# A change to a kernel

A Trainium2 kernel in Tile. Each change is traced through the code before it is run; then its result is given, and at the end why.

## The reference

~~~python
import jax, jax.numpy as jnp
from jax import lax
import numpy as np
D_MODEL = 1024
BATCH = 1
SEQ = 1024
DEPTH = 2
DEC_BATCH = 1
DEC_SEQ = 64
PAST_LEN = 256
CHUNK = 64
N_MIXERS = 2
N_POOL = (DEPTH + 1) // 2
N_HGRN = DEPTH // 2
POOL_WINDOWS = (2, 4, 8, 16)
POOL_GROUPS = len(POOL_WINDOWS)
POOL_GW = D_MODEL // POOL_GROUPS
POOL_CACHE = min(max(POOL_WINDOWS) - 1, PAST_LEN)
HG_HEAD_DIM = 128
HG_HEADS = D_MODEL // HG_HEAD_DIM
D_FF = 2816
CONV_W = 3
EPS = 1e-6
kernel_name = 'pool_hgrn2_convffn_stream_step'
F32 = jnp.float32
def rmsnorm(x, g):
    xf = x.astype(F32)
    y = xf * lax.rsqrt(jnp.mean(xf * xf, axis=-1, keepdims=True) + EPS)
    return (y * g.astype(F32)).astype(x.dtype)
def pool_mix(h, hist, pos0, w, scale):
    L = h.shape[1]
    P = hist.shape[1]
    ext = jnp.concatenate([hist.astype(h.dtype), h], axis=1)
    c = jnp.pad(jnp.cumsum(ext.astype(F32), axis=1), ((0, 0), (1, 0), (0, 0)))
    end = jnp.arange(L) + P + 1
    pos = jnp.arange(L) + pos0
    outs = []
    for g, win in enumerate(POOL_WINDOWS):
        sl = slice(g * POOL_GW, (g + 1) * POOL_GW)
        cg = c[..., sl]
        lo = jnp.maximum(end - win, 0)
        wsum = cg[:, P + 1:] - jnp.take(cg, lo, axis=1)
        div = jnp.minimum(win, pos + 1).astype(F32)
        d = wsum / div[None, :, None] - h[..., sl].astype(F32)
        outs.append(jnp.einsum('bld,de->ble', d.astype(h.dtype), w[g]))
    y = jnp.concatenate(outs, axis=-1) * scale
    return y, ext[:, -POOL_CACHE:]
def hgrn_chunk(S, inp):
    q, k, v, g = inp
    C = q.shape[2]
    b = jnp.cumsum(g, axis=2)
    causal = jnp.tril(jnp.ones((C, C), dtype=bool))
    diff = b[:, :, :, None, :] - b[:, :, None, :, :]
    decay = jnp.exp(jnp.where(causal[None, None, :, :, None], diff, -jnp.inf))
    A = jnp.einsum('bhtk,bhsk,bhtsk->bhts', q, k, decay)
    o = jnp.einsum('bhtk,bhkv->bhtv', q * jnp.exp(b), S) + jnp.einsum('bhts,bhsv->bhtv', A, v)
    bC = b[:, :, -1:, :]
    S_new = jnp.exp(bC[:, :, 0, :])[..., None] * S + jnp.einsum('bhsk,bhsv->bhkv', k * jnp.exp(bC - b), v)
    return S_new, o
def hgrn_mix(h, S0, w_in, lb, gn, w_out):
    B, L, _ = h.shape
    proj = jnp.einsum('bld,de->ble', h, w_in).astype(F32)
    zq, zf, zi, zg = jnp.split(proj, 4, axis=-1)
    lbf = lb.astype(F32)
    q = jax.nn.silu(zq)
    log_f = jnp.logaddexp(jnp.log(lbf), jnp.log1p(-lbf) + jax.nn.log_sigmoid(zf))
    k = (1.0 - lbf) * jax.nn.sigmoid(-zf)
    C = CHUNK if L % CHUNK == 0 else L
    nc = L // C
    def to_chunks(a):
        return a.reshape(B, nc, C, HG_HEADS, HG_HEAD_DIM).transpose(1, 0, 3, 2, 4)
    S_fin, o = lax.scan(hgrn_chunk, S0.astype(F32), (to_chunks(q), to_chunks(k), to_chunks(zi), to_chunks(log_f)))
    o = o.transpose(1, 0, 3, 2, 4).reshape(B, L, HG_HEADS, HG_HEAD_DIM)
    o = o * lax.rsqrt(jnp.mean(o * o, axis=-1, keepdims=True) + EPS) * gn.astype(F32).reshape(HG_HEADS, HG_HEAD_DIM)
    o = o.reshape(B, L, D_MODEL) * jax.nn.silu(zg)
    y = jnp.einsum('bld,de->ble', o.astype(h.dtype), w_out)
    return y, S_fin
def conv_ffn(h, hist, w_up, cw, cb, w_down):
    L = h.shape[1]
    up = jnp.einsum('bld,df->blf', h, w_up)
    gate_pre, val = jnp.split(up, 2, axis=-1)
    ext = jnp.concatenate([hist.astype(up.dtype), gate_pre], axis=1)
    conv = cb
    for j in range(CONV_W):
        conv = conv + cw[j] * ext[:, j:j + L]
    hid = jax.nn.silu(conv.astype(F32)) * val.astype(F32)
    y = jnp.einsum('blf,fd->bld', hid.astype(h.dtype), w_down)
    return y, ext[:, -(CONV_W - 1):]
def trunk(x, pool_hist, hgrn_S, conv_hist, pos0, lb_all, norm_mix_g, pool_w, pool_scale, hgrn_w_in,
          hgrn_norm_g, hgrn_w_out, norm_ffn_g, ffn_w_up, ffn_conv_w, ffn_conv_b, ffn_w_down, norm_out_g):
    new_pool, new_hgrn, new_conv = [], [], []
    for i in range(DEPTH):
        hn = rmsnorm(x, norm_mix_g[i])
        j = i // N_MIXERS
        if i % N_MIXERS == 0:
            y, st = pool_mix(hn, pool_hist[j], pos0, pool_w[j], pool_scale[j])
            new_pool.append(st)
        else:
            y, st = hgrn_mix(hn, hgrn_S[j], hgrn_w_in[j], lb_all[i], hgrn_norm_g[j], hgrn_w_out[j])
            new_hgrn.append(st)
        x = x + y.astype(x.dtype)
        hn = rmsnorm(x, norm_ffn_g[i])
        y, cs = conv_ffn(hn, conv_hist[i], ffn_w_up[i], ffn_conv_w[i], ffn_conv_b[i], ffn_w_down[i])
        new_conv.append(cs)
        x = x + y.astype(x.dtype)
    x = rmsnorm(x, norm_out_g)
    return x, jnp.stack(new_pool), jnp.stack(new_hgrn), jnp.stack(new_conv)
def setup_inputs(seed: int = 0) -> dict:
    key = jax.random.key(seed)
    ks = jax.random.split(key, 18)
    n = jax.random.normal
    D, F = D_MODEL, D_FF
    return {
        'x_prompt': n(ks[0], (BATCH, SEQ, D), F32),
        'x_sample': n(ks[1], (DEC_BATCH, DEC_SEQ, D), F32),
        'state_pool': n(ks[2], (N_POOL, DEC_BATCH, POOL_CACHE, D), F32),
        'state_hgrn': 0.5 * n(ks[3], (N_HGRN, DEC_BATCH, HG_HEADS, HG_HEAD_DIM, HG_HEAD_DIM), F32),
        'state_ffn_conv': n(ks[4], (DEPTH, DEC_BATCH, CONV_W - 1, F), F32),
        'norm_mix_g': 1.0 + 0.02 * n(ks[5], (DEPTH, D), F32),
        'pool_w': n(ks[6], (N_POOL, POOL_GROUPS, POOL_GW, POOL_GW), F32) * POOL_GW ** -0.5,
        'pool_scale': 1.0 + 0.1 * n(ks[7], (N_POOL, D), F32),
        'hgrn_w_in': n(ks[8], (N_HGRN, D, 4 * D), F32) * D ** -0.5,
        'hgrn_lb_logits': 0.1 * n(ks[9], (DEPTH, D), F32),
        'hgrn_norm_g': 1.0 + 0.02 * n(ks[10], (N_HGRN, D), F32),
        'hgrn_w_out': n(ks[11], (N_HGRN, D, D), F32) * D ** -0.5,
        'norm_ffn_g': 1.0 + 0.02 * n(ks[12], (DEPTH, D), F32),
        'ffn_w_up': n(ks[13], (DEPTH, D, 2 * F), F32) * D ** -0.5,
        'ffn_conv_w': n(ks[14], (DEPTH, CONV_W, F), F32) * CONV_W ** -0.5,
        'ffn_conv_b': 0.01 * n(ks[15], (DEPTH, F), F32),
        'ffn_w_down': n(ks[16], (DEPTH, F, D), F32) * F ** -0.5,
        'norm_out_g': 1.0 + 0.02 * n(ks[17], (D,), F32),
    }
def reference(x_prompt, x_sample, state_pool, state_hgrn, state_ffn_conv, norm_mix_g, pool_w, pool_scale,
              hgrn_w_in, hgrn_lb_logits, hgrn_norm_g, hgrn_w_out, norm_ffn_g, ffn_w_up, ffn_conv_w,
              ffn_conv_b, ffn_w_down, norm_out_g):
    sm = jax.nn.softmax(hgrn_lb_logits.astype(F32), axis=0)
    lb_all = jnp.cumsum(sm, axis=0) - sm[0]
    weights = (norm_mix_g, pool_w, pool_scale, hgrn_w_in, hgrn_norm_g, hgrn_w_out, norm_ffn_g,
               ffn_w_up, ffn_conv_w, ffn_conv_b, ffn_w_down, norm_out_g)
    Bp = x_prompt.shape[0]
    p_pool = [jnp.zeros((Bp, 0, D_MODEL), x_prompt.dtype) for _ in range(N_POOL)]
    p_hgrn = [jnp.zeros((Bp, HG_HEADS, HG_HEAD_DIM, HG_HEAD_DIM), F32) for _ in range(N_HGRN)]
    p_conv = [jnp.zeros((Bp, CONV_W - 1, D_FF), x_prompt.dtype) for _ in range(DEPTH)]
    y_prompt, pool_p, hgrn_p, conv_p = trunk(x_prompt, p_pool, p_hgrn, p_conv, 0, lb_all, *weights)
    s_pool = [state_pool[j] for j in range(N_POOL)]
    s_hgrn = [state_hgrn[j] for j in range(N_HGRN)]
    s_conv = [state_ffn_conv[i] for i in range(DEPTH)]
    y_sample, pool_s, hgrn_s, conv_s = trunk(x_sample, s_pool, s_hgrn, s_conv, PAST_LEN, lb_all, *weights)
    return (y_prompt, y_sample, pool_p, pool_s, hgrn_p, hgrn_s, conv_p, conv_s)
_drawn_inputs = setup_inputs
def setup_inputs(seed=0):
    import zlib
    import numpy as np
    out = dict(_drawn_inputs(seed))
    spreads = {}
    factors = {'hgrn_norm_g': 7.268, 'ffn_conv_b': 8.0, 'norm_out_g': 2.871}
    for name, (base, spread) in spreads.items():
        noise = np.random.default_rng([zlib.crc32(name.encode()), seed]).standard_normal(out[name].shape)
        drawn = base * np.exp(spread * noise) if base else spread * noise
        out[name] = __import__('jax').numpy.asarray(drawn.astype(out[name].dtype))
    for name, factor in factors.items():
        out[name] = (out[name] * factor).astype(out[name].dtype)
    return out
~~~

## The kernel

This version passes the check below. Parts that the changes do not touch are left out, as marked.

~~~python
from contextlib import ExitStack
import numpy as np
import concourse.bass as bass
import concourse.tile as tile
from concourse import mybir
from concourse._compat import with_exitstack
F32 = mybir.dt.float32
F32R = mybir.dt.float32r
I32 = mybir.dt.int32
U8 = mybir.dt.uint8
AF = mybir.ActivationFunctionType
ALU = mybir.AluOpType
AX = mybir.AxisListType
P = 128
D = 1024
ND = 8
NF = 22
H = 8
EPS = 1e-6
LAT_LEVEL, LAT_COPY, LAT_STATE, LAT_RMS, LAT_START, LAT_DIAG, LAT_LAST = 3.21, 1.44, 1.7, 8.95, 0.77, 1.94, 1.54
LAT_OG = (5.59, 2.06)
L_HID, L_PD = 8.5, 0.01
L_TOK, L_WR = (1.84, 7.56, 15.25), (0.5, 6.74, 6.97)
T_FILL = 6.3
N_SUM = (3.73, 5.0, 7.29, 3.53)
N_RSTD = (5.22, 6.22, 6.06, 6.57)
N_LATER = (4.0, 6.0)
N_STEP = (0.6, 1.62, 1.34, 0.0)
N_END = (-7.13, -6.74, -4.0, 0.0)
L_MIX = (1.4, 3.0)
NK = 3
MW = 3 * P // 2
SEQ = 1024
NS = 64
CH = [(0, 384, 0), (384, 384, 0), (768, 256, 64)]
NCOL = [a + b for _, a, b in CH]
NMAX = 384
TW = 96
HW_ = D // 2
NR, NR_G = 8, 4
NRAW = 5
SLOT = NMAX + 4
WINS = (2, 4, 8, 16)
PG_MIX0, PG_MIX1, PG_FFN0, PG_FFN1, PG_OUT, PG_PSC, PG_GN, PG_L0, PG_L1 = (8 * i for i in range(9))
PG_CW = 72
PG_CB = PG_CW + 2 * 3 * NF
PG_HIST = PG_CB + 2 * NF
PG_N = PG_HIST + 2 * 2 * NF
@with_exitstack
def trunk_kernel(ctx: ExitStack, tc: tile.TileContext, xtok, xs_tok, hist_tok, xf, par, gmix, pw, winm, ident_in,
                 masks_in, w_up, w_dn, w_in, w_out, s0, y_out, npool, nhg, nconv):
    nc = tc.nc
    PSUM = bass.MemoryType.PSUM
    cons = ctx.enter_context(tc.tile_pool(name="cons", bufs=1))
    xp = ctx.enter_context(tc.tile_pool(name="xp", bufs=1))
    hnp = ctx.enter_context(tc.tile_pool(name="hnp", bufs=1))
    rawp = ctx.enter_context(tc.tile_pool(name="rawp", bufs=NRAW))
    wp = ctx.enter_context(tc.tile_pool(name="wp", bufs=1))
    wk = ctx.enter_context(tc.tile_pool(name="wk", bufs=1))
    tiny = ctx.enter_context(tc.tile_pool(name="tiny", bufs=2))
    shared = ctx.enter_context(tc.tile_pool(name="shared", bufs=1))
    ROOM = {"w0": 4 * HW_, "w1": 4 * HW_, "q0": 2 * NMAX, "q1": 2 * NMAX, "S": 4 * P, "x": NMAX}
    ROOM.update((f"{a}{i}", NMAX) for a in ("f", "k", "gt", "vt") for i in range(2))
    def room(nm, tag, w=None, dt=F32):
        return shared.tile([P, w or ROOM[tag]], dt, name=nm, tag=tag, bufs=1)
    uses = {}
    def turn(tag, n):
        uses[tag] = uses.get(tag, -1) + 1
        return uses[tag] % n
    pA = ctx.enter_context(tc.tile_pool(name="pA", bufs=3, space=PSUM))
    pB = ctx.enter_context(tc.tile_pool(name="pB", bufs=5, space=PSUM))
    def bankA(nm):
        return pA.tile([P, 512], F32, name=nm, tag="A")
    def bankB(nm):
        return pB.tile([P, 512], F32, name=nm, tag="B")
    queue = []
    loaded = {}
    places = {}
    free = [(i, False) for i in range(NR)]
    extra_w = []
    def load_ready(most=None):
        while queue and (most is None or len(loaded) < most):
            ph, key, make = queue[0]
            own = [p for p in free if p[1]] if ph == "g" and key[:2] not in (("out", H - 2), ("out", H - 1)) else []
            p = own[0] if own else next((p for p in free if not p[1]), None)
            if p is None:
                return
            free.remove(p)
            queue.pop(0)
            places[key] = p
            i, extra = p
            nm = "_".join(str(k) for k in key)
            if extra:
                hi, lo = (extra_w[i // 2][:, (i % 2 * 2 + b) * HW_:(i % 2 * 2 + b + 1) * HW_] for b in range(2))
            else:
                hi = wp.tile([P, HW_], F32R, name=f"whi{nm}", tag=f"whi{i}", bufs=1)
                lo = wp.tile([P, HW_], F32R, name=f"wlo{nm}", tag=f"wlo{i}", bufs=1)
            src = make(nm)
            nc.scalar.copy(hi, src)
            nc.gpsimd.tensor_tensor(lo, src, hi.bitcast(F32), op=ALU.subtract)
            loaded[key] = (hi, lo)
    def raw_block(nm, src, i):
        raw = rawp.tile([P, HW_], F32, name=f"raw{nm}", tag="raw")
        nc.sync.dma_start(raw, src[:, i * HW_:(i + 1) * HW_])
        return raw
    def q_unit(ph, key, src, halves=(0, 1)):
        for i in halves:
            queue.append((ph, key + (i,), lambda nm, i=i: raw_block(nm, src, i)))
    PARTS = {"a11": (0,), "a12": (1,), "a21": (2,), "a22": (3,), "a5": (0, 1, ALU.add), "a2": (2, 3, ALU.add),
             "a1": (0, 3, ALU.add), "a7": (1, 3, ALU.subtract), "a6": (2, 0, ALU.subtract)}
    def q_mix(key, gate, val, part):
        bs = PARTS[part]
        def make(nm):
            t = [raw_block(f"{nm}_{b}", (gate, val)[b // 2], b % 2) for b in bs[:2]]
            if len(t) > 1:
                nc.vector.tensor_tensor(t[0], t[0], t[1], op=bs[2])
            return t[0]
        queue.append(("f", key + (part,), make))
    def drop(*keys):
        for k in keys:
            p = places.pop(k)
            free.append(p)
        load_ready()
    def both(*key):
        return key + (0,), key + (1,)
    def get(key):
        return loaded[key]
    def unit(key, o):
        return loaded[key + (o // HW_,)], slice(o % HW_, o % HW_ + P)
    def need(*keys):
        while any(k not in loaded for k in keys):
            yield 0.0, 0.5
    def mm3(ps, w, wsl, a_hi, a_lo, first, last, more=False):
        nc.tensor.matmul(ps, w[0][:, wsl], a_hi, start=first, stop=False, skip_group_check=more)
        nc.tensor.matmul(ps, w[0][:, wsl], a_lo, start=False, stop=False, skip_group_check=more)
        nc.tensor.matmul(ps, w[1][:, wsl], a_hi, start=False, stop=last, skip_group_check=more)
    def split(hi, lo, src, lo_eng):
        nc.scalar.copy(hi, src)
        lo_eng.tensor_tensor(lo, src, hi.bitcast(F32), op=ALU.subtract)
    groups = [[2 * i, 2 * i + 1] for i in range(11)]
    PLAIN = ("a11", "a12", "a21", "a22")
    def ffn_units(l):
        def mixes(j, parts, x=""):
            for p in parts:
                q_mix(("up" + x, l, j), w_up[l, j], w_up[l, NF + j], p)
        def dn(js):
            for i in range(2):
                for j in js:
                    q_unit("f", ("dn", l, j), w_dn[l, j], (i,))
        for gi, (j0, j1) in enumerate(groups):
            if gi == 0:
                for j in (j0, j1):
# ... lines 153 to 178 left out
    ffn_units(1)
    tasks = []
    class Task:
        def __init__(self, make, prio, deps=(), tail=0.0):
            self.make, self.prio, self.deps, self.tail = make, prio, list(deps), tail
            self.gen, self.ready, self.done, self.value = None, 0.0, None, None
            tasks.append(self)
        def when(self):
            t = self.ready
            for d, lag in self.deps:
                if d.done is None:
                    return None
                t = max(t, d.done + lag)
            return t
    def fill(t):
        n = int(t / 0.22)
        if n > 0:
            ps = bankB("fill")
            for _ in range(n):
                nc.tensor.matmul(ps[:, :P], warm, warm, start=True, stop=True)
    def run(now, now_max):
        cnt=0
        while tasks:
            cnt+=1
            if cnt>60000:
                import inspect
                msg=[(t.prio,t.done,t.gen and t.gen.gi_frame and (t.gen.gi_code.co_name,t.gen.gi_frame.f_lineno, t.gen.gi_yieldfrom and (t.gen.gi_yieldfrom.gi_code.co_name,t.gen.gi_yieldfrom.gi_frame.f_locals.get('t'),t.gen.gi_yieldfrom.gi_frame.f_lineno, t.gen.gi_yieldfrom.gi_yieldfrom and str(t.gen.gi_yieldfrom.gi_yieldfrom.gi_frame.f_locals)[:200]))) for t in tasks if t.when() is not None]
                raise RuntimeError(str((now,msg,free,places,[q[1] for q in queue[:3]])))
            best = soon = None
            for t in tasks:
                w = t.when()
                if w is None:
                    continue
                if w <= now and (best is None or t.prio < best.prio):
                    best = t
                if soon is None or w < soon[0]:
                    soon = (w, t)
            if best is None:
                fill(min(soon[0] - now, now_max - now))
                now, best = soon
            if best.gen is None:
                best.gen = best.make()
            try:
                cost, lag = next(best.gen)
                now += cost
                best.ready = now + lag
            except StopIteration as e:
                best.value, best.done = e.value, now + best.tail
                tasks.remove(best)
    def mmc(n, passes=1):
        return passes * (n / 2.4 + 2.5) / 1e3
    ident = cons.tile([P, P], F32, name="ident")
    warm = cons.tile([P, P], F32, name="warm")
    nc.vector.memset(warm, 1.0)
    act0 = tiny.tile([P, 4], F32, name="act0", tag="ss")
    nc.vector.memset(act0, 0.0)
    nc.scalar.activation(act0, act0, AF.Exp)
    prm = cons.tile([P, PG_N], F32, name="prm")
    ncv = [cons.tile([P, NF, 4], F32, name=f"ncv{l}") for l in range(2)]
    x = [xp.tile([P, ND, NCOL[c]], F32, name=f"x{c}") for c in range(3)]
    hn_hi = [hnp.tile([P, ND, NCOL[c]], F32R, name=f"hnhi{c}") for c in range(3)]
    hn_lo = [hnp.tile([P, ND, NCOL[c]], F32R, name=f"hnlo{c}") for c in range(3)]
    quarter = [tuple(a[i % 2][:, i // 2 * 4:i // 2 * 4 + 4, :] for a in (hn_hi, hn_lo)) for i in range(4)]
    mix = {(t, k): (h[:, k, :], lo[:, k, :]) for t, (h, lo) in zip("2345", quarter) for k in range(4)}
    mixed = set()
    ROWS = [[("w0", 0), ("w0", 2), ("w1", 0), ("w1", 2), ("w0", 1), ("w0", 3), ("w1", 1), ("w1", 3)],
            [("q0", 0), ("q0", 1), ("k0", 0), ("gt0", 0), ("w0", 4), ("x", 0), ("w1", 4), ("f0", 0)]]
    T1 = [("q1", 0), ("q1", 1), ("f1", 0), ("k1", 0), ("gt1", 0), ("vt1", 0), ("S", 0), ("vt0", 0)]
    T76 = [[("w0", i) for i in range(4)], [("w0", 4), ("q0", 0), ("q0", 1), ("x", 0)],
           [("w1", i) for i in range(4)], [("w1", 4), ("f0", 0), ("k0", 0), ("gt0", 0)]]
    held = {}
    def piece(what, tag, i, dt):
        if held.get(tag, (None,))[0] != what:
            held[tag] = what, room(f"{what}{tag}", tag, None, dt)
        return held[tag][1][:, i * NMAX:(i + 1) * NMAX]
    def row(l, c, d):
        return piece(f"row{l}", *ROWS[c][d], F32)
    def slot(nm, tag, bufs=1, dt=F32, w=SLOT):
        return wk.tile([P, w], dt, name=nm, tag=tag, bufs=bufs)
    def col(base, i):
        return prm[:, base + i:base + i + 1]
    def rstd(ss, nb, nm):
        t = tiny.tile([P, 3, 4], F32, name=f"nt_{nm}", tag="newton")
# ... lines 262 to 274 left out
    def blocks(c):
        n = NCOL[c]
        return [(b * P, min(P, n - b * P)) for b in range((n + P - 1) // P)]
    last_proj = []
    def norm(c, gbase, nm, kind):
        final = kind == 3
        n = NCOL[c]
        tags = ("ge", 3, "cv", 3) if kind == 2 else ("e", 2, "v", 2)
        acc = [slot(f"acc{i}_{nm}", *tags[:2]) for i in range(2)]
        for d in range(ND):
            a = acc[d % 2][:, :n]
            if d < 2:
                nc.scalar.activation(a, x[c][:, d, :], AF.Square)
            else:
                sq = slot(f"sq_{nm}{d}", *tags[2:])
                last = nc.scalar.activation(sq[:, :n], x[c][:, d, :], AF.Square)
                (nc.vector if kind == 0 or final and c == 2 or d % 2 else nc.gpsimd).tensor_tensor(a, a, sq[:, :n], op=ALU.add)
        if final:
            with tc.issue_after(last.ins):
                for d in range(ND):
                    nc.scalar.activation(x[c][:, d, :], x[c][:, d, :], AF.Copy, scale=col(gbase, d))
        yield 0.0, N_SUM[kind] + N_LATER[0] * (kind == 1 and c > 0)
        a0, acc = acc
        nc.vector.tensor_tensor(acc[:, :n], acc[:, :n], a0[:, :n], op=ALU.add)
        acc = acc[:, :n]
        pt = bankB(f"nps_{nm}")
        blk = blocks(c)
        for i, (o, w) in enumerate(blk):
            nc.tensor.transpose(pt[:w, i * P:(i + 1) * P], acc[:, o:o + w], ident)
        ss = tiny.tile([P, 4], F32, name=f"ss_{nm}", tag="ss")
        full = sum(1 for _, w in blk if w == P)
        if full < len(blk):
            nc.vector.memset(ss[:, :len(blk)], 1.0)
        nc.vector.tensor_reduce(ss[:, :full], pt[:, :full * P].rearrange("p (b f) -> p b f", f=P), axis=AX.X, op=ALU.add)
        for i, (o, w) in enumerate(blk):
            if w < P:
                nc.vector.tensor_reduce(ss[:w, i:i + 1], pt[:w, i * P:(i + 1) * P], axis=AX.X, op=ALU.add)
        r = rstd((ss[:, :len(blk)], D), len(blk), nm)
        yield 0.11 * len(blk), N_RSTD[kind] + N_LATER[1] * (kind == 1 and c > 0)
        pr = bankB(f"nr_{nm}")
        for i, (o, w) in enumerate(blk):
            nc.tensor.transpose(pr[:, o:o + w], r[:w, i:i + 1].to_broadcast([w, P]), ident[:w, :w])
        if kind == 0 and c < 2:
            nc.scalar.copy(piece("r0", *T1[6 + c], F32), pr[:, :n])
        if final:
            rs = slot(f"r_{nm}", "cv", 3)
            nc.scalar.copy(rs[:, :n], pr[:, :n])
        while kind == 2 and c < 2 and not last_proj:
            yield 0.0, 0.2
        for d in range(ND):
            if final:
                on_pool = c < 2 or d in (2, 5)
                eng, r_ = (nc.gpsimd, rs) if on_pool else (nc.vector, pr)
                eng.tensor_tensor(x[c][:, d, :], x[c][:, d, :], r_[:, :n], op=ALU.mult)
                if c < 2 and d % 2 or c == 2 and (d % 2 == 0 or d == ND - 1):
                    d0 = d - (0 < d and (c < 2 or d % 2 == 0))
                    nc.sync.dma_start(y_out[c][:, d0:d + 1, :], x[c][:, d0:d + 1, :])
            else:
                t = row(1, c, d) if kind == 2 and c < 2 else slot(f"hn_{nm}{d}", "cv", 3)
                last = nc.vector.scalar_tensor_tensor(t[:, :n], x[c][:, d, :], col(gbase, d), pr[:, :n], op0=ALU.mult, op1=ALU.mult)
                split(hn_hi[c][:, d, :], hn_lo[c][:, d, :], t[:, :n], (nc.vector, nc.gpsimd)[d % 2 or kind == 2])
                if d < ND - 1:
                    yield 0.0, N_STEP[kind]
        return last.ins
    def sums(l, gbase, after, used):
        if l == 0:
            for c in range(2):
                for d in range(ND):
                    with tc.issue_after(after.value):
                        nc.vector.scalar_tensor_tensor(row(0, c, d), x[c][:, d, :], col(gbase, d), piece("r0", *T1[6 + c], F32), op0=ALU.mult, op1=ALU.mult)
        for t in "413":
            while t in "43" and used["43".index(t)].done is None:
                yield 0.0, 0.5
            for k in range(4):
                a, b, op = {"4": (row(l, 0, k + 4), row(l, 0, k), ALU.subtract), "1": (row(l, 0, k), row(l, 1, k + 4), ALU.add),
                            "3": (row(l, 1, k), row(l, 1, k + 4), ALU.subtract)}[t]
                with tc.issue_after(after.value):
                    m = slot(f"sum{l}{t}{k}", "ev"[k % 2], 2)[:, :NMAX]
                    nc.vector.tensor_tensor(m, a, b, op=op)
                    if t == "1":
                        mix[t, k] = tuple(piece(f"mix{l}", *T1[2 * k + i], F32R) for i in range(2))
                    split(*mix[t, k], m, nc.gpsimd)
                yield 0.0, L_MIX[0]
            mixed.add((l, t))
        for k in (0, 2):
            ms = []
            for i in range(2):
                for u in range(2):
                    ms.append(slot(f"sum{l}{'76'[u]}{k + i}", *(("cv", 3), ("hr", 2))[u])[:, :NMAX])
                    a, b = (row(l, 0, k + i + 4), row(l, 1, k + i + 4)) if u == 0 else (row(l, 0, k + i), row(l, 1, k + i))
                    nc.vector.tensor_tensor(ms[-1], a, b, op=ALU.add)
            yield 0.0, L_MIX[1]
            for i in range(2):
                for u in range(2):
                    mix["76"[u], k + i] = tuple(piece(f"mix{l}", *T76[k + i][2 * u + v], F32R) for v in range(2))
                    split(*mix["76"[u], k + i], ms[2 * i + u], nc.gpsimd)
                yield 0.0, L_MIX[1]
        mixed.update(((l, "7"), (l, "6")))
    lbt = cons.tile([P, 6, ND], F32, name="lbt")
    def lower_bound():
        lg = prm[:, PG_L0:PG_L0 + 16].rearrange("p (a b) -> p a b", a=2)
        nc.vector.tensor_tensor(lbt[:, 0], lg[:, 0], lg[:, 1], op=ALU.max)
        nc.vector.tensor_tensor(lbt[:, 1], lg[:, 0], lbt[:, 0], op=ALU.subtract)
        nc.vector.tensor_tensor(lbt[:, 2], lg[:, 1], lbt[:, 0], op=ALU.subtract)
        nc.scalar.activation(lbt[:, 1:3], lbt[:, 1:3], AF.Exp)
        nc.vector.tensor_tensor(lbt[:, 3], lbt[:, 1], lbt[:, 2], op=ALU.add)
        nc.vector.reciprocal(lbt[:, 3], lbt[:, 3])
        nc.vector.tensor_tensor(lbt[:, 1], lbt[:, 1], lbt[:, 3], op=ALU.mult)
        nc.vector.tensor_tensor(lbt[:, 2], lbt[:, 2], lbt[:, 3], op=ALU.mult)
        nc.vector.tensor_tensor(lbt[:, 4], lbt[:, 1], lbt[:, 2], op=ALU.add)
        nc.vector.tensor_tensor(lbt[:, 4], lbt[:, 4], lbt[:, 1], op=ALU.subtract)
        nc.vector.tensor_scalar(lbt[:, 5], lbt[:, 4], -1.0, 1.0, op0=ALU.mult, op1=ALU.add)
    wm = [room(f"wm{i}", tag) for i, tag in enumerate(("f0", "f1", "k0"))]
    xts = [None, 0]
    toks = []
    for c, (t0, npmt, nsmp) in enumerate(CH):
        lst = [(t, min(TW, t0 + npmt - t)) for t in range(t0, t0 + npmt, TW)]
        toks.append(lst + ([(-1, NS)] if nsmp else []))
    def token_sums(c):
        lst = []
        for i, (t, w) in enumerate(toks[c]):
            if c == 1 and i < 2:
                xt = x[2].rearrange("p d n -> p (d n)")[:, i * D:(i + 1) * D]
            else:
                if xts[1] % 2 == 0:
                    xts[0] = room(f"xt{t}", f"w{xts[1] // 2 % 2}")
                xt = xts[0][:, xts[1] % 2 * D:(xts[1] % 2 + 1) * D]
                xts[1] += 1
            if t < 0:
                rows, k, var = NS, NS + 15, 2
                nc.sync.dma_start(xt[:NS], xs_tok)
                ld = nc.sync.dma_start(xt[NS:k], hist_tok)
            else:
                rows, var = (w, 1) if t == 0 else (w + 16, 0)
                k = rows
                ld = nc.sync.dma_start(xt[:rows], xtok[t + w - rows:t + w])
            lst.append((t, w, xt, rows, k, var))
        if c == 0:
            for i in (1, 0):
                nc.sync.dma_start(wm[i], winm[i])
            nc.sync.dma_start(ident, ident_in)
            load_ready(2)
            nc.sync.dma_start(prm, par)
        ss = tiny.tile([P, 4], F32, name=f"pss{c}", tag="ss")
        nc.vector.memset(ss[:, :4], 1.0)
        for i, (t, w, xt, rows, k, var) in enumerate(lst):
            junk = hn_lo[c].rearrange("p d n -> p (d n)")[:, (i % 2) * D:(i % 2 + 1) * D]
            if c == 0 and i % 2:
                nc.vector.tensor_tensor_reduce(junk[:rows], xt[:rows], xt[:rows], 1.0, 0.0, ALU.mult, ALU.add, ss[:rows, i:i + 1])
            else:
                nc.scalar.activation(junk[:rows], xt[:rows], AF.Square, accum_out=ss[:rows, i:i + 1])
        if c == 0:
            nc.sync.dma_start(x[c], xf[c])
        else:
            with tc.issue_after(ld.ins):
                nc.sync.dma_start(x[c], xf[c])
        if c == 0:
            load_ready(6)
        if c == 1:
            lower_bound()
            nc.sync.dma_start(wm[2], winm[2])
            with tc.issue_after(ld.ins):
                load_ready()
        return lst, ss
        yield
    def pool_diffs(c, lst, ss):
        n, npmt = NCOL[c], CH[c][1]
        r = rstd((ss[:, :len(lst)], D), len(lst), f"p{c}")
        wr = []
        for i, (t, w, xt, rows, k, var) in enumerate(lst):
            if t < 0:
                continue
            wt = room(f"wr{t}", ("k1", "gt0", "gt1", "vt1")[turn("wr", 4)])
            if i % 2:
                nc.scalar.activation(wt[:rows], wm[var][:rows], AF.Copy, scale=r[:rows, i:i + 1])
            else:
                nc.vector.tensor_scalar(wt[:rows], wm[var][:rows], r[:rows, i:i + 1], None, op0=ALU.mult)
            wr.append(wt)
        if c == 2:
            for o in range(2):
                cs = slice(o * HW_, (o + 1) * HW_)
                gB = room(f"gB{o}", f"q{o}", HW_)
                nc.sync.dma_start(gB, gmix[:, cs].to_broadcast([P, HW_]))
                for i, (t, w, xt, rows, k, var) in enumerate(lst):
                    if t < 0:
                        nc.vector.scalar_tensor_tensor(xt[:rows, cs], xt[:rows, cs], r[:rows, i:i + 1], gB[:rows], op0=ALU.mult, op1=ALU.mult)
                        nc.scalar.dma_start(npool[1][:, cs], xt[49:64, cs])
                    elif t == SEQ - 64:
                        nc.vector.scalar_tensor_tensor(gB[64:80], xt[64:80, cs], r[64:80, i:i + 1], gB[64:80], op0=ALU.mult, op1=ALU.mult)
                        nc.scalar.dma_start(npool[0][:, cs], gB[65:80])
        yield 0.0, L_WR[c]
        def diffs(d):
            pd = bankB(f"pd{c}_{d}")
            o = 0
            for i, (t, w, xt, rows, k, var) in enumerate(lst):
                wt = wm[var] if t < 0 else wr[i]
                nc.tensor.matmul(pd[:, o:o + w], xt[:k, d * P:(d + 1) * P], wt[:k, d // 2 * TW:d // 2 * TW + w], start=True, stop=True)
                o += w
            g = col(PG_MIX0, d)
            nc.scalar.activation(hn_hi[c][:, d, :npmt], pd[:, :npmt], AF.Copy, scale=g)
            nc.vector.scalar_tensor_tensor(hn_lo[c][:, d, :npmt], pd[:, :npmt], g, hn_hi[c][:, d, :npmt].bitcast(F32), op0=ALU.mult, op1=ALU.subtract)
            if npmt < n:
                split(hn_hi[c][:, d, npmt:], hn_lo[c][:, d, npmt:], pd[:, npmt:n], nc.vector)
        for d in range(ND):
            diffs(d)
            yield len(lst) * mmc(TW, 4), 0.0
    def pool_mix(c):
        n = NCOL[c]
        for e in range(ND):
            g = e // 2
            pe = bankB(f"pe{c}{e}")
            for kt in range(2):
                o = (g % 2) * 512 + kt * 256 + (e % 2) * P
                mm3(pe[:, :n], *unit(("pw", g // 2), o), hn_hi[c][:, 2 * g + kt, :], hn_lo[c][:, 2 * g + kt, :], kt == 0, kt == 1)
            nc.vector.scalar_tensor_tensor(x[c][:, e, :], pe[:, :n], col(PG_PSC, e), x[c][:, e, :], op0=ALU.mult, op1=ALU.add)
            yield mmc(n, 6), 0.0
        if c == 2:
            drop(*both("pw", 0), *both("pw", 1))
    hn_ready = []
    for c in range(3):
        ts = Task(lambda c=c: token_sums(c), 10 + c, [(tk, 0.0)] if c else [])
        tk = Task(lambda c=c, ts=ts: pool_diffs(c, *ts.value), 7 + c, [(ts, L_TOK[c])])
        pm = Task(lambda c=c: pool_mix(c), 4 + c, [(tk, L_PD)])
        hn_ready.append(Task(lambda c=c: norm(c, PG_FFN0, f"f0{c}", 0), c, [(pm, 0.0)], N_END[0]))
    late_deps = [(tk, 0.0)]
    main = [1000]
    def ffn(l, hn_ready, late_deps, gbase, nm, kind):
        carry = cons.tile([P, NF, 2], F32, name=f"carry{l}", tag="carry")
        N0, N2 = NCOL[0], NCOL[2]
        def conv(j, c, ge):
# ... lines 505 to 507 left out
            if nsmp:
                hb = PG_HIST + (l * NF + j) * 2
                nc.gpsimd.tensor_copy(ge[:, npmt + 2:npmt + 4], prm[:, hb:hb + 2])
                wd = n + 2
                nc.gpsimd.tensor_copy(ncv[l][:, j, 0:2], ge[:, npmt:npmt + 2])
                nc.gpsimd.tensor_copy(ncv[l][:, j, 2:4], ge[:, npmt + 2 + nsmp:npmt + 4 + nsmp])
            cw = [PG_CW + (l * 3 + i) * NF + j for i in range(3)]
            cb = PG_CB + l * NF + j
            t = slot(f"cv{l}_{j}_{c}", "cv", 3)
            nc.scalar.activation(t[:, :wd], ge[:, 2:2 + wd], AF.Identity, bias=prm[:, cb:cb + 1], scale=prm[:, cw[2]:cw[2] + 1])
            nc.vector.scalar_tensor_tensor(t[:, :wd], ge[:, 0:wd], prm[:, cw[0]:cw[0] + 1], t[:, :wd], op0=ALU.mult, op1=ALU.add)
# ... lines 519 to 521 left out
        def hidden(j, jj, c, t, val, hid):
            n = NCOL[c]
            npmt, nsmp = CH[c][1:]
            hr = slot(f"hr{l}_{j}_{c}", "hr", 2)
            nc.vector.tensor_tensor(hr[:, :npmt], t[:, :npmt], val[:, :npmt], op=ALU.mult)
            if nsmp:
                nc.vector.tensor_tensor(hr[:, npmt:n], t[:, npmt + 2:n + 2], val[:, npmt:n], op=ALU.mult)
            hid[c][jj] = (slot(f"hh{l}_{j}_{c}", f"hh{c}", 2, F32R, n), slot(f"hl{l}_{j}_{c}", f"hl{c}", 2, F32R, n))
            split(hid[c][jj][0], hid[c][jj][1], hr[:, :n], nc.vector)
        def prod(ps, key, t, first=True):
            yield from need(key)
            while t not in "25" and (l, t) not in mixed:
                yield 0.0, 0.5
            for k in range(4):
                mm3(ps[:, :N0], get(key), slice(k * P, k * P + P), *mix[t, k], first and k == 0, k == 3, not first)
                if k < 3:
                    yield mmc(N0, 3), 0.0
        def kept(nm, tag, bufs, ps):
            m = slot(nm, tag, bufs)[:, :N0]
            nc.scalar.copy(m, ps[:, :N0])
            return m
        def plain(j, jj, c, hid, x=""):
# ... lines 544 to 547 left out
            for ps, parts in ((pg, PLAIN[:2]), (pv, PLAIN[2:])):
                for kt in range(ND):
                    w = key + (parts[kt // 4],)
                    yield from need(w)
                    mm3(ps[:, :n], get(w), slice(kt % 4 * P, kt % 4 * P + P), hn_hi[c][:, kt, :], hn_lo[c][:, kt, :], kt == 0, kt == ND - 1)
                    if kt % 4 == 3 and c == 2:
                        drop(w)
                    if kt < ND - 1:
                        yield mmc(n, 3), 0.0
                if ps is pg:
                    ge = slot(f"ge{l}_{j}_{c}", "ge", 3)
                    if c == 0:
                        nc.gpsimd.memset(ge[:, 0:2], 0.0)
                    else:
                        nc.gpsimd.tensor_copy(ge[:, 0:2], carry[:, j, :])
                    nc.scalar.copy(ge[:, 2:2 + npmt], pg[:, :npmt])
                    if nsmp:
                        nc.scalar.copy(ge[:, npmt + 4:n + 4], pg[:, npmt:n])
                    else:
                        nc.gpsimd.tensor_copy(carry[:, j, :], ge[:, npmt:npmt + 2])
                    cv = conv(j, c, ge)
                    yield mmc(n, 3), 0.0
            hidden(j, jj, c, cv, pv, hid)
            yield mmc(n, 3), 0.0
        class Block:
            def __init__(self, j, jj, hid):
                self.j, self.jj, self.hid, self.key = j, jj, hid, ("up", l, j)
            def part(self, t, keep=False):
                j, jj, hid, key, nm = self.j, self.jj, self.hid, self.key, f"{l}_{self.j}"
                w = key + ({"3": "a11", "4": "a22"}.get(t, "a" + t),)
                if t in "345" or t == "2":
                    bank = "x" if t in "35" else "y"
                    chained = t in "52"
                    if not chained:
                        setattr(self, bank, bankA(f"p{bank}{nm}"))
                    ps = getattr(self, bank)
                else:
                    ps, chained = bankB(f"pz{t}{nm}"), False
                yield from prod(ps, w, t, not chained)
                if not keep:
                    drop(w)
                if t in "341":
                    if hasattr(self, "e"):
                        nc.vector.tensor_tensor(self.e, self.e, ps[:, :N0], op=ALU.add)
                    else:
                        self.e = kept(f"e{nm}", "e", 2, ps)
                elif t == "5":
                    self.ge1 = slot(f"ge{nm}_1", "ge", 3)
                    nc.scalar.copy(self.ge1[:, 2:2 + N0], ps[:, :N0])
                    nc.gpsimd.tensor_copy(carry[:, j, :], self.ge1[:, N0:N0 + 2])
                elif t == "2":
                    self.v0 = kept(f"v{nm}", "v", 2, ps)
                elif t == "7":
                    g0 = slot(f"g{nm}", "g", 1)[:, :N0]
                    nc.gpsimd.tensor_tensor(g0, self.e, self.ge1[:, 2:2 + N0], op=ALU.subtract)
                    ge0 = slot(f"ge{nm}_0", "ge", 3)
                    nc.gpsimd.memset(ge0[:, 0:2], 0.0)
                    nc.gpsimd.tensor_tensor(self.e, self.e, self.v0, op=ALU.subtract)
                    nc.vector.tensor_tensor(ge0[:, 2:2 + N0], g0, ps[:, :N0], op=ALU.add)
                    nc.gpsimd.tensor_copy(self.ge1[:, 0:2], ge0[:, N0:N0 + 2])
                    hidden(j, jj, 0, conv(j, 0, ge0), self.v0, hid)
                else:
# ... lines 610 to 612 left out
        def parts(*steps):
            for b, t in steps:
                yield from b.part(t)
        def up_a(b, end, first="3"):
            for t in first + "34".replace(first, "") + "15":
                yield from b.part(t, t in "43" and not end)
            if not end:
                yield from plain(b.j, b.jj, 2, b.hid)
        def up_b(b, end):
            yield from parts(*((b, t) for t in ("27" if end else "276")))
        def down(js, cs, hid):
            yield from need(*(k for j in js for k in both("dn", l, j)))
            for d in range(ND):
                for c in cs:
                    n = NCOL[c]
                    pd = bankB(f"dn{l}_{js[0]}_{c}_{d}")
                    for jj, j in enumerate(js):
                        mm3(pd[:, :n], *unit(("dn", l, j), d * P), hid[c][jj][0], hid[c][jj][1], jj == 0, jj == len(js) - 1)
                    nc.vector.tensor_tensor(x[c][:, d, :], x[c][:, d, :], pd[:, :n], op=ALU.add)
                    if c == 2 and d % 4 == 3:
                        drop(*(("dn", l, j, d // 4) for j in js))
                    yield mmc(n, 3 * len(js)), 0.0
        def finish():
            nc.sync.dma_start(nconv[l], ncv[l])
            return
            yield
        prev, before = None, None
        def task(make, *deps):
            main[0] += 1
            return Task(make, main[0], [d if isinstance(d, tuple) else (d, 0.0) for d in deps])
# ... lines 643 to 661 left out
        after, dn = [], prev
# ... lines 663 to 679 left out
        free.extend((i, True) for i in range(NR_G))
# ... lines 681 to 687 left out
    def buf(tag):
        i = turn(tag, 2)
        return room(f"{tag}{uses[tag]}_", f"{tag}{i}")
    S = {}
# ... lines 692 to 731 left out
    def core(h, c, pr, stage):
# ... lines 733 to 739 left out
        nm = f"{h}_{c}"
        if smp:
            S[("s", h)] = cons.tile([P, P], F32, name=f"S0_{h}", tag="S0")
            nc.sync.dma_start(S[("s", h)], s0[h])
        def to_tokens(dst, src, nm2):
            pt = bankB(nm2)
            for i, (o, w) in enumerate(blk):
                nc.tensor.transpose(pt[:w, i * P:(i + 1) * P], src[:, o:o + w], ident)
            nc.scalar.copy(dst[:, :full * P], pt[:, :full * P])
            if smp:
                nc.scalar.copy(dst[:NS, so:so + P], pt[:NS, so:so + P])
        at = slot(f"at{nm}", "e", 2)[:, :NMAX]
        def prod(a, b, nm2):
            ps = bankB(nm2)
            for o, w in blk:
                nc.tensor.matmul(ps[:w, o:o + w], a[:, o:o + w], b[:, o:o + w], start=True, stop=True)
            return ps
        tp = slot(f"tp{nm}", "v", 2)
        tl = [f[:, :n]]
        def totals(last):
            while len(tl) <= last:
                lev = len(tl) - 1
                m = (n if lev < 6 else so) >> (lev + 1)
                o = sum(a.shape[-1] for a in tl[1:])
                two = tl[-1][:, :2 * m].rearrange("p (m two) -> p m two", two=2)
                nc.vector.tensor_tensor(tp[:, o:o + m], two[:, :, 0], two[:, :, 1], op=ALU.mult)
                tl.append(tp[:, o:o + m])
# ... lines 767 to 783 left out
            def times(dst, src, fac, num=1):
                fac = fac.unsqueeze(3).to_broadcast([P, m, num, hh])
                nc.vector.tensor_tensor(dst, src, fac, op=ALU.mult)
# ... lines 787 to 854 left out
        ss = tiny.tile([P, 4], F32, name=f"gss{nm}", tag="gss")
# ... lines 856 to 885 left out
    def outp(h, c, ogs):
        n = NCOL[c]
        yield from need(*both("out", h), *both("out", h + 1))
        for d in range(ND):
            ps = bankB(f"op{h}_{c}_{d}")
            for i in range(2):
                mm3(ps[:, :n], *unit(("out", h + i), d * P), ogs[i][0], ogs[i][1], i == 0, i == 1)
            nc.vector.tensor_tensor(x[c][:, d, :], x[c][:, d, :], ps[:, :n], op=ALU.add)
            yield mmc(n, 6), 0.0
        if c == 2:
            drop(*both("out", h), *both("out", h + 1))
# ... lines 897 to 943 left out
def _masks():
    s = np.arange(P)[:, None]
    out = []
    for h in (1, 4, 16):
        for d in (1, 2, 3):
            t = np.arange(P)
            t = t[t % (4 * h) // h >= d][None, :]
            out.append((s // (4 * h) == t // (4 * h)) & (s // h == t // h - d))
    return np.concatenate(out, axis=1).astype(np.float32)
def kernel(x_prompt, x_sample, state_pool, state_hgrn, state_ffn_conv, norm_mix_g, pool_w, pool_scale, hgrn_w_in,
# ... lines 954 to 957 left out
    A = np.ascontiguousarray
# ... lines 959 to 962 left out
    def cols(a):
        a = np.asarray(a)
        return a.reshape(-1, P).T
# ... lines 966 to 988 left out
    ap = {k: nc.dram_tensor(k, v.shape, mybir.dt.from_np(v.dtype), kind="ExternalInput").ap() for k, v in ins.items()}
    def out(name, shape):
        return nc.dram_tensor(name, shape, F32, kind="ExternalOutput").ap()
    y = [out(f"y{c}_out", (P, ND, NCOL[c])) for c in range(3)]
    npool = out("npool_out", (2, 15, D))
# ... lines 994 to 1008 left out
~~~

## The check

Each version is built for the chip and then run in the instruction-level simulator with its race detector on. The run must end, and the outputs must be finite and agree with the reference within bounds. A version can fail by a data race, a semaphore race, a deadlock, NaN or inf, wrong values, a read of memory that it has not written, or a refusal by the build. The simulator fills memory that was never written with NaN and refuses most reads of bytes that still belong to an earlier tile. Tile gives a tile its slot at its first write; tiles of one tag take their slots in the order in which the code first writes them, while other ready work may be reordered; a deadlock over slots is found when the kernel is built.

## Change 1, to the kernel above

~~~diff
--- before.py
+++ after.py
@@ -25,9 +25,10 @@
 N_SUM = (3.73, 5.0, 7.29, 3.53)
 N_RSTD = (5.22, 6.22, 6.06, 6.57)
 N_LATER = (4.0, 6.0)
+L_ROWS = 9.0
 N_STEP = (0.6, 1.62, 1.34, 0.0)
 N_END = (-7.13, -6.74, -4.0, 0.0)
-L_MIX = (1.4, 3.0)
+L_MIX = (1.0, 6.0)
 NK = 3
 MW = 3 * P // 2
 SEQ = 1024
@@ -197,13 +198,7 @@
             for _ in range(n):
                 nc.tensor.matmul(ps[:, :P], warm, warm, start=True, stop=True)
     def run(now, now_max):
-        cnt=0
         while tasks:
-            cnt+=1
-            if cnt>60000:
-                import inspect
-                msg=[(t.prio,t.done,t.gen and t.gen.gi_frame and (t.gen.gi_code.co_name,t.gen.gi_frame.f_lineno, t.gen.gi_yieldfrom and (t.gen.gi_yieldfrom.gi_code.co_name,t.gen.gi_yieldfrom.gi_frame.f_locals.get('t'),t.gen.gi_yieldfrom.gi_frame.f_lineno, t.gen.gi_yieldfrom.gi_yieldfrom and str(t.gen.gi_yieldfrom.gi_yieldfrom.gi_frame.f_locals)[:200]))) for t in tasks if t.when() is not None]
-                raise RuntimeError(str((now,msg,free,places,[q[1] for q in queue[:3]])))
             best = soon = None
             for t in tasks:
                 w = t.when()
@@ -314,7 +309,9 @@
         pr = bankB(f"nr_{nm}")
         for i, (o, w) in enumerate(blk):
             nc.tensor.transpose(pr[:, o:o + w], r[:w, i:i + 1].to_broadcast([w, P]), ident[:w, :w])
-        if kind == 0 and c < 2:
+        if kind == 0 and c == 1:
+            yield 0.0, L_ROWS
+        if kind == 0 and c == 0:
             nc.scalar.copy(piece("r0", *T1[6 + c], F32), pr[:, :n])
         if final:
             rs = slot(f"r_{nm}", "cv", 3)
@@ -330,18 +327,22 @@
                     d0 = d - (0 < d and (c < 2 or d % 2 == 0))
                     nc.sync.dma_start(y_out[c][:, d0:d + 1, :], x[c][:, d0:d + 1, :])
             else:
-                t = row(1, c, d) if kind == 2 and c < 2 else slot(f"hn_{nm}{d}", "cv", 3)
+                if kind == 2 and c < 2 or kind == 0 and c == 1:
+                    t = row(kind // 2, c, d)
+                elif kind == 0 and c < 2:
+                    t = slot(f"hn_{nm}{d}", ("hh1", "hl1")[d % 2], 2, F32, NMAX)
+                else:
+                    t = slot(f"hn_{nm}{d}", "cv", 3)
                 last = nc.vector.scalar_tensor_tensor(t[:, :n], x[c][:, d, :], col(gbase, d), pr[:, :n], op0=ALU.mult, op1=ALU.mult)
-                split(hn_hi[c][:, d, :], hn_lo[c][:, d, :], t[:, :n], (nc.vector, nc.gpsimd)[d % 2 or kind == 2])
+                split(hn_hi[c][:, d, :], hn_lo[c][:, d, :], t[:, :n], (nc.vector, nc.gpsimd)[d % 2 and kind == 1])
                 if d < ND - 1:
                     yield 0.0, N_STEP[kind]
         return last.ins
     def sums(l, gbase, after, used):
         if l == 0:
-            for c in range(2):
-                for d in range(ND):
-                    with tc.issue_after(after.value):
-                        nc.vector.scalar_tensor_tensor(row(0, c, d), x[c][:, d, :], col(gbase, d), piece("r0", *T1[6 + c], F32), op0=ALU.mult, op1=ALU.mult)
+            for d in range(ND):
+                with tc.issue_after(after.value):
+                    nc.vector.scalar_tensor_tensor(row(0, 0, d), x[0][:, d, :], col(gbase, d), piece("r0", *T1[6], F32), op0=ALU.mult, op1=ALU.mult)
         for t in "413":
             while t in "43" and used["43".index(t)].done is None:
                 yield 0.0, 0.5
@@ -353,7 +354,7 @@
                     nc.vector.tensor_tensor(m, a, b, op=op)
                     if t == "1":
                         mix[t, k] = tuple(piece(f"mix{l}", *T1[2 * k + i], F32R) for i in range(2))
-                    split(*mix[t, k], m, nc.gpsimd)
+                    split(*mix[t, k], m, nc.vector)
                 yield 0.0, L_MIX[0]
             mixed.add((l, t))
         for k in (0, 2):
@@ -367,7 +368,7 @@
             for i in range(2):
                 for u in range(2):
                     mix["76"[u], k + i] = tuple(piece(f"mix{l}", *T76[k + i][2 * u + v], F32R) for v in range(2))
-                    split(*mix["76"[u], k + i], ms[2 * i + u], nc.gpsimd)
+                    split(*mix["76"[u], k + i], ms[2 * i + u], nc.vector)
                 yield 0.0, L_MIX[1]
         mixed.update(((l, "7"), (l, "6")))
     lbt = cons.tile([P, 6, ND], F32, name="lbt")
@@ -450,18 +451,16 @@
             else:
                 nc.vector.tensor_scalar(wt[:rows], wm[var][:rows], r[:rows, i:i + 1], None, op0=ALU.mult)
             wr.append(wt)
-        if c == 2:
-            for o in range(2):
-                cs = slice(o * HW_, (o + 1) * HW_)
-                gB = room(f"gB{o}", f"q{o}", HW_)
-                nc.sync.dma_start(gB, gmix[:, cs].to_broadcast([P, HW_]))
-                for i, (t, w, xt, rows, k, var) in enumerate(lst):
-                    if t < 0:
-                        nc.vector.scalar_tensor_tensor(xt[:rows, cs], xt[:rows, cs], r[:rows, i:i + 1], gB[:rows], op0=ALU.mult, op1=ALU.mult)
-                        nc.scalar.dma_start(npool[1][:, cs], xt[49:64, cs])
-                    elif t == SEQ - 64:
-                        nc.vector.scalar_tensor_tensor(gB[64:80], xt[64:80, cs], r[64:80, i:i + 1], gB[64:80], op0=ALU.mult, op1=ALU.mult)
-                        nc.scalar.dma_start(npool[0][:, cs], gB[65:80])
+        def load_g(o):
+            gB = room(f"gB{o}", "q1", HW_)
+            nc.sync.dma_start(gB, gmix[:, o * HW_:(o + 1) * HW_].to_broadcast([P, HW_]))
+            return gB
+        for i, (t, w, xt, rows, k, var) in enumerate(lst):
+            if t < 0:
+                for o in range(2):
+                    cs = slice(o * HW_, (o + 1) * HW_)
+                    nc.vector.scalar_tensor_tensor(xt[:rows, cs], xt[:rows, cs], r[:rows, i:i + 1], load_g(o)[:rows], op0=ALU.mult, op1=ALU.mult)
+                nc.scalar.dma_start(npool[1], xt[49:64])
         yield 0.0, L_WR[c]
         def diffs(d):
             pd = bankB(f"pd{c}_{d}")
@@ -478,6 +477,14 @@
         for d in range(ND):
             diffs(d)
             yield len(lst) * mmc(TW, 4), 0.0
+        if c == 2:
+            for o in range(2):
+                gB = load_g(o)
+                for i, (t, w, xt, rows, k, var) in enumerate(lst):
+                    if t == SEQ - 64:
+                        cs = slice(o * HW_, (o + 1) * HW_)
+                        nc.vector.scalar_tensor_tensor(gB[64:80], xt[64:80, cs], r[64:80, i:i + 1], gB[64:80], op0=ALU.mult, op1=ALU.mult)
+                        nc.scalar.dma_start(npool[0][:, cs], gB[65:80])
     def pool_mix(c):
         n = NCOL[c]
         for e in range(ND):
~~~

### Trace

1. Hunks in the diff's order.
 - Constants: `L_ROWS = 9.0` is new and `L_MIX` becomes (1.0, 6.0). Both move the tracing order.
 - `run`: the iteration guard goes.
 - `norm`: kind 0, c 1 yields `L_ROWS` while holding `pr` in a B bank. The `r0` copy is left for c 0 only (tag S). Kind 0, c 1 writes `row(0, 1, d)` directly (q0, k0, gt0, w0, x, w1, f0). Kind 0, c 0 takes temporaries from hh1/hl1. The low split moves to Vector for kinds 0 and 2.
 - `sums`: it rebuilds only the c 0 rows, and its splits go to Vector.
 - `pool_diffs`: gB moves from q0/q1 to q1 alone. The sample half stays before the yield and uses one npool DMA. The prompt tail moves after the diffs.

2. Constants and guard. `cnt` and `msg` have no other reader, so removing them alters no instruction.

3. Row arguments. `row(kind // 2, c, d)` gives row(0,1,d) for kind 0 and row(1,c,d) for kind 2. The first trip d=0 goes to q0 columns 0:384. d=4 goes to w0 piece 4, columns 1536:1920, inside 4*512 = 2048. d=7 goes to f0. `sums` later asks for `row(0, 1, k)` with the same `what` "row0", so `held` returns the same tiles. It also writes row(0,0,*) into the w0/w1 tiles that norm(1) opened, in other pieces. Every row read in "413" and "76" has a writer: c 1 from norm, c 0 from the loop over `x[0]`.

4. Does an old tenant of those tags get traced after norm(1) opens them? That would be a slot cycle: wr of chunk 2 uses gt0. If row(0,1,3) took gt0 first, wr would wait for `sums`, which comes later. The clock of `run` decides.
 - Let T be the end of pool_diffs(1). token_sums(2) is ready at T; pool_mix(1) is ready at T+0.01. token_sums(2) costs 0 and is done at T, so pool_diffs(2) opens at T+15.25.
 - pool_mix(1) has 8 steps of 6*0.1625 = 0.975 and ends near T+7.81. norm(1) runs there, then at +11.54 (cost 0.33), then at +17.09, where it yields 9.0 and returns at +26.09.
 - The wr tiles (k1, gt0, gt1) and the reads of wm[0] for scaling are thus traced about 10.8 us before the rows. Were token_sums(2) to slip behind pool_mix(1), the opening would be T+23.06, still earlier.

5. xt in w0/w1. The counter `xts[1]` gives chunk 0 the values 0..3 (w0, w1), chunk 1 the values 4, 5 (w0), and chunk 2 the values 6, 7 (w1) and 8, 9 (w0). The chunk 2 tiles are opened at T, before row(0,1,4) near +28.5. No xt follows, so `held["w0"]` cannot go stale.

6. Diffs of chunk 2 begin at +22.22 and take 8 steps of 4*0.17 = 0.68, ending near +27.7. Rows d=0..2 are traced at +26.09, +26.7 and +27.3, so the last diffs come after row d=2 (k0, where wm[2] sits). Does that row wait for something that waits for it? Its slot needs the matmuls of `diffs(6)` and `diffs(7)`. Those need xt, the wr tiles, wm[2] and a B bank, none of which comes from row(0,1,2). The waiting write is simply not ready, while later ready work may go ahead.

7. B banks. `pr` of norm(1) stays live from +17.09 until all its rows are written, and those rows wait for chunk 2's diffs. Five B banks exist; one is held, and four serve pd tiles, which drain through ScalarE and VectorE copies without needing `pr`. Slots come from a pool of free ones, so no later tile must have precisely that bank. Norm kind 2 also holds `pr` across `while kind == 2 and c < 2 and not last_proj`. The hold costs a bank and closes no circle.

8. gB in q1. The sample part opens gB0, multiplies, opens gB1, multiplies, all before the yield. Each tile has one reader, so the next opens when that reader is done. Width 512 fits the room of 768. `xt[:64]` is fully scaled in both halves before any diffs matmul reads it, and `xt[49:64]` goes out as [15,1024], matching npool[1]. History rows 64:79 are untouched, as the sample window needs.

9. Prompt tail after the diffs. t=960 has w=64 and rows=80. Here `xt[64:80]` is still raw, since only t<0 is altered in place, and `r[64:80, i]` was computed over 80 rows. Is r overwritten meanwhile? norm(1) called `rstd` at +11.54, before this one. The next caller is norm(2), whose pool_mix(2) depends on this task's end. Even otherwise, the slot is released only after the last accessor. All operands start at partition 64, one quadrant. gB[65:80] is 15 rows, correct for positions 1009..1023. The tail reader of xt in w0 is traced near +27.7, ahead of row(0,1,4).
 Could mix "1" claim q1 in between? Norm(1) finishes tracing near +30.3, past this task, so a `sums` that follows it comes later too.

10. hh1/hl1 temporaries. `slot(f"hh{l}_{j}_{c}", f"hh{c}", 2, F32R, n)` at c 1 has n=384, so NMAX at 4 bytes is the same size and SBUF does not grow. Norm(0) uses four tiles of each tag, each read by its split straight away. Blocks depending on normalised data come afterwards.

11. Engine index: `d % 2 and kind == 1` yields 0, False or True, a valid tuple index. Kind 1 keeps its alternation; kinds 0 and 2 use Vector. Vector reads SBUF F32 with an F32R bitcast and writes SBUF, which is legal. Both inputs start at partition 0.

12. `sums` on Vector. The splits inside `tc.issue_after(after.value)` gain an edge to the norm's last `scalar_tensor_tensor`, which their input `m` carried already. So no new cycle arises. c 0 reads r0 from `T1[6]`, tag S, the tile norm(0) writes. vt0 for c 1 has lost writer and reader together. S turns into mix only at k=3 of "1", after all c 0 rows are traced.

13. The longer yield `L_MIX[1]` keeps both hr and two cv slots of `ms` open while main tasks trace. Their splits need only `ms` and the T76 rooms. For k=0, 1 those are w0, q0 and x, whose rows 0, 1, 4, 5 are read by adds already traced. For k=2, 3 they are w1, f0, k0 and gt0, again read before. Products of "7" and "6" wait for `mixed`. Once all four `ms` tiles are written, none of them needs a later hr or cv slot.

14. `conv`, `plain`, `rstd`, `part` and the ffn task wiring are left out or partly left out. The names `after` and `used` are passed there and the printed diff does not alter them.

15. Weighing. The riskiest new access is norm(1) writing gt0, f0 and w0, tags that pool_diffs(2) uses too. It is closed by `yield 0.0, L_ROWS`, which puts the rows behind chunk 2's wr tiles by roughly ten simulated microseconds, and by dependencies that point only one way for xt and wm[2]. Remaining doubt lies in slot pressure on B and in the unseen wiring. The forecast is a pass; if it fails, a slot deadlock is the likeliest form.

Verdict before the run: it passes the check (chance of passing: 86 in 100).

### Result

The version passed the check. It also gave the right result on a Trainium2 chip.

## Why change 1 passed

A near version gave wrong values:

~~~text
output 0 (1, 1024, 1024): relative error 1.130e-06 (under 2e-2 is asked for); farthest at (0, 688, 80): -2.517399787902832 for -2.5173821449279785
output 1 (1, 64, 1024): relative error 2.810e-02 (under 2e-2 is asked for); farthest at (0, 0, 1018): -1.1936428546905518 for -1.611392617225647
output 2 (1, 1, 15, 1024): relative error 2.145e-07 (under 2e-2 is asked for); farthest at (0, 0, 2, 167): 3.4059860706329346 for 3.40598464012146
output 3 (1, 1, 15, 1024): relative error 2.118e-07 (under 2e-2 is asked for); farthest at (0, 0, 2, 154): 3.3951194286346436 for 3.3951210975646973
[cut]
~~~

From that version to this one (the hunks that bear on the fault; 6 others are left out):

~~~diff
--- before.py
+++ after.py
@@ -453,4 +452,14 @@
                 nc.vector.tensor_scalar(wt[:rows], wm[var][:rows], r[:rows, i:i + 1], None, op0=ALU.mult)
             wr.append(wt)
+        def load_g(o):
+            gB = room(f"gB{o}", "q1", HW_)
+            nc.sync.dma_start(gB, gmix[:, o * HW_:(o + 1) * HW_].to_broadcast([P, HW_]))
+            return gB
+        for i, (t, w, xt, rows, k, var) in enumerate(lst):
+            if t < 0:
+                for o in range(2):
+                    cs = slice(o * HW_, (o + 1) * HW_)
+                    nc.vector.scalar_tensor_tensor(xt[:rows, cs], xt[:rows, cs], r[:rows, i:i + 1], load_g(o)[:rows], op0=ALU.mult, op1=ALU.mult)
+                nc.scalar.dma_start(npool[1], xt[49:64])
         yield 0.0, L_WR[c]
         def diffs(d):
@@ -471,12 +480,8 @@
         if c == 2:
             for o in range(2):
-                cs = slice(o * HW_, (o + 1) * HW_)
-                gB = room(f"gB{o}", f"q{o}", HW_)
-                nc.sync.dma_start(gB, gmix[:, cs].to_broadcast([P, HW_]))
+                gB = load_g(o)
                 for i, (t, w, xt, rows, k, var) in enumerate(lst):
-                    if t < 0:
-                        nc.vector.scalar_tensor_tensor(xt[:rows, cs], xt[:rows, cs], r[:rows, i:i + 1], gB[:rows], op0=ALU.mult, op1=ALU.mult)
-                        nc.scalar.dma_start(npool[1][:, cs], xt[49:64, cs])
-                    elif t == SEQ - 64:
+                    if t == SEQ - 64:
+                        cs = slice(o * HW_, (o + 1) * HW_)
                         nc.vector.scalar_tensor_tensor(gB[64:80], xt[64:80, cs], r[64:80, i:i + 1], gB[64:80], op0=ALU.mult, op1=ALU.mult)
                         nc.scalar.dma_start(npool[0][:, cs], gB[65:80])
~~~

The place most easily broken is the sample tile of chunk 2. Prompt tokens get their norm through scaled windows (`wr[i]`) and their gain through `scale=g`. The sample does not: `wt = wm[var] if t < 0 else wr[i]` uses the plain window, and its columns leave `pd` through `split` without `g`. The matmul over `xt[:k, ...]` therefore needs sample rows already multiplied by `r` and `gB`. The passing version does this in place, both halves, before `yield 0.0, L_WR[c]` and the first `diffs(d)`.

The near version had that multiply in the `if c == 2:` block after the diffs loop, so the matmuls read raw `x_sample` rows. Output 1 came out at 2.810e-02, farthest at token 0. Inputs are drawn with unit variance and gains near 1, so the error is likely small for that reason. Output 3 stayed right (2.118e-07), because `npool[1]` is sent after the late scaling. Output 0 stayed right because prompt tokens take their norm from `wr[i]` and their gain from `scale=g`, and output 2 because `npool[0]` is sent after the prompt tail is scaled into `gB`.

The deciding rule comes from the code: an in-place write must be traced before the reads that need its value, since Tile derives the order of dependent accesses to one tile from the order in which they are traced.

The trace in hindsight. Step 8 decided it: "fully scaled in both halves before any diffs matmul reads it". Step 9 closed the other half, the prompt tail that may stay raw until after the diffs. One statement of step 6 is false: by its own clock `diffs(7)` is traced at 22.22 + 7*0.68 = 26.98, before row d=2 at about 27.3, and 27.66 is only where its cost ends, so every read of wm[2] is traced before the row that takes k0. The slot question that step 6 raises does not arise there, and its conclusion stands. Recounted: 8*0.975 = 7.8, 17.09 + 9.0 = 26.09, 22.22 + 8*0.68 = 27.66, and `xt` counters 8 and 9 in w0 all hold. Step 15 ranked the row writes as riskiest, while the near run broke at the sample scaling. The pass settles the doubts over B banks and slots in steps 6, 7 and 13. Steps 7 and 13 leaned partly on unseen wiring of the ffn tasks, as step 14 admits.

To carry over. When an in-place scaling is moved across a loop in Tile code, check each branch's reader separately: which one takes its scale from elsewhere and which one needs the buffer already scaled.
